# A change to a kernel

A Trainium2 kernel in raw Bass. Each change is traced through the code before it is run; then its result is given, and at the end why.

## The inputs

From the reference program:

~~~python
D_MODEL = 1024
BATCH = 1
SEQ = 256
DEPTH = 2
N_A_LAYERS = DEPTH // 2
N_B_LAYERS = DEPTH - N_A_LAYERS
N_DENSE_LAYERS = (DEPTH + 1) // 2
N_MOE_LAYERS = DEPTH // 2
MLA_HEADS = 8
MLA_NOPE = 64
MLA_ROPE = 32
MLA_V = 64
MLA_QK = MLA_NOPE + MLA_ROPE
MLA_Q_LORA = 384
MLA_KV_LORA = 256
ROPE_BASE = 10000.0
SB_HEADS = 16
SB_KV_HEADS = 4
SB_GROUP = SB_HEADS // SB_KV_HEADS
SB_HEAD_DIM = 64
D_FF = 2816
N_EXPERTS = 8
TOP_K = 2
D_FF_EXPERT = 2816
PLE_DIM = 256
Q_BLOCK = 128
EPS = 1e-6
kernel_name = "yoco_mla_stickbreaking_moe_ple"
~~~

The reference program's inputs, by name, type and shape:

~~~text
x: float32 [1, 256, 1024]
p: float32 [2, 1, 256, 256]
positions: int32 [1, 256]
norm_attn_a: float32 [1, 1024]
w_a_in: float32 [1, 1024, 672]
norm_q_lat: float32 [1, 384]
norm_kv_lat: float32 [1, 256]
w_q_up: float32 [1, 384, 768]
w_kv_up: float32 [1, 256, 1024]
qk_norm_q: float32 [1, 96]
qk_norm_k: float32 [1, 96]
w_a_out: float32 [1, 512, 1024]
norm_kv_shared: float32 [1024]
w_kv_shared: float32 [1024, 512]
norm_attn_b: float32 [1, 1024]
w_q_b: float32 [1, 1024, 1024]
w_o_b: float32 [1, 1024, 1024]
norm_ffn: float32 [2, 1024]
w_ffn_gu: float32 [1, 1024, 5632]
w_ffn_down: float32 [1, 2816, 1024]
w_router: float32 [1, 1024, 8]
w_exp_gu: float32 [1, 8, 1024, 5632]
w_exp_down: float32 [1, 8, 2816, 1024]
norm_ple: float32 [2, 1024]
w_ple_gate: float32 [2, 1024, 1024]
w_ple_up: float32 [2, 256, 1024]
~~~

## The kernel

This version passes the check below. Parts that the changes do not touch are left out, as marked.

~~~python
from contextlib import ExitStack
import math
import numpy as np
import concourse.bass as bass
from concourse import mybir
F32 = mybir.dt.float32
F32R = mybir.dt.float32r
I32 = mybir.dt.int32
ALU = mybir.AluOpType
ACT = mybir.ActivationFunctionType
AX = mybir.AxisListType
P = 128
D = 1024
T = 256
NT = T // P
KD = D // P
EPS = 1e-6
HA, NOPE, ROPE, VD = 8, 64, 32, 64
HALF = ROPE // 2
QK = NOPE + ROPE
QL, KVL = 384, 256
NLAT = (QL + KVL) // P
ROPE_BASE = 10000.0
HB, G, HD = 16, 4, 64
FF = 2816
GW = 256
NG = FF // GW
# ... lines 28 to 32 left out
NSPLIT = 3
NEG = -1.0e30
G_ATTN_A, G_FFN, G_PLE, G_KVS, G_ATTN_B, G_LAT = 0, 8, 24, 40, 48, 56
NGAIN = G_LAT + NLAT
def ring_plan():
    order = [("a_in", u) for u in range(3)] + [("q_up", 0), ("q_up", 1), ("kv_up", 0)]
    order += [("a_out", u) for u in range(2)]
    def swiglu(gu, down):
        units = []
        for g in range(NG):
            units += [(gu, 2 * g), (gu, 2 * g + 1)]
            if g:
# ... lines 45 to 51 stand in the diff
    expert = swiglu("gu", "down")
# ... lines 53 to 55 left out
def build(nc, a, out):
    order, expert_units, tail, FRONT = ring_plan()
    UNITS = len(expert_units)
    place = {k: i for i, k in enumerate(order)}
# ... lines 60 to 62 left out
    def sb(name, shape, dt=F32, stack=None):
        return (stack or es).enter_context(nc.sbuf_tensor(name, shape, dt))
    def sem(name):
        return es.enter_context(nc.semaphore(name))
    ps = es.enter_context(nc.psum_tensor("ps", [P, 8, 512], F32))
    ring = sb("ring", [P, NSLOT, SLOT])
    h = sb("h", [P, NT, D])
    hs = sb("hs", [P, NT, D])
    hnT = sb("hnT", [P, KD, T])
    junk = sb("junk", [P, D])
    ident = sb("ident", [P, P])
    lower = sb("lower", [P, P])
    before = sb("before", [P, P])
# ... lines 76 to 79 left out
    gains_raw = sb("gains_raw", [NGAIN, P])
    gainT = sb("gainT", [P, NGAIN])
    pT = sb("pT", [P, 2, 2, T])
# ... lines 83 to 89 stand in the diff
    maskA = sb("maskA", [P, 3 * P], F32, ph)
    gq = sb("gq", [P, 2, QK], F32, ph)
    pos_i = sb("pos_i", [P, NT], I32, ph)
# ... lines 93 to 98 left out
    lat_sq = sb("lat_sq", [P, 2, NT], F32, ph)
    lat_rstd = sb("lat_rstd", [P, 2, NT], F32, ph)
# ... lines 101 to 105 left out
    qk_sq = sb("qk_sq", [P, 2, NT, HA], F32, ph)
    qk_rstd = sb("qk_rstd", [P, 2, NT, HA], F32, ph)
# ... lines 108 to 116 left out
    oTA = sb("oTA", [P, 4, T], F32, ph)
    ph.close()
    ph = ExitStack()
# ... lines 120 to 126 left out
    d_high = sb("d_high", [P, 2, T], F32R, dense_parts)
    d_low = sb("d_low", [P, 2, T], F32R, dense_parts)
# ... lines 129 to 153 left out
    last = ExitStack()
# ... lines 155 to 159 left out
    ph = ExitStack()
    sig0 = sb("sig0", [P, NT, D], F32, ph)
    ph.close()
    sig = (sig0, sig1)
    ph = ExitStack()
    hnT2 = sb("hnT2", [P, KD, T], F32, ph)
    negT = sb("negT", [P, P], F32, ph)
# ... lines 167 to 181 stand in the diff
    a_ready, lat_sq_done, lat_scaled, lat_T, latT_done = map(
        sem, ("a_ready", "lat_sq_done", "lat_scaled", "lat_T", "latT_done"))
    q_done, kv_done, kpe_spread, qkv_copied, qk_ready = map(
        sem, ("q_done", "kv_done", "kpe_spread", "qkv_copied", "qk_ready"))
    qk_T, qT_done, kT_done = map(sem, ("qk_T", "qT_done", "kT_done"))
    sc_ready, sc_read, exp_done, probs_ready, probs_T, probsT_done, oA_ready, oTA_done, a_out_ready, o_b_ready = map(
# ... lines 188 to 197 stand in the diff
        sem, ("lg_ready", "top_done", "gexp_done", "picked_done", "pos_ready", "route_done"))
    e_pick, e_pick_g, e_pickT, e_pickT_done, e_xg, e_xg_full, e_xg_high, e_xg_low, e_gu_half, e_gu, e_silu_done, e_act_done = map(
        sem, ("e_pick", "e_pick_g", "e_pickT", "e_pickT_done", "e_xg", "e_xg_full", "e_xg_high", "e_xg_low", "e_gu_half", "e_gu", "e_silu_done", "e_act_done"))
    e_T, e_high_done, e_low_done, e_down, e_y_low, e_y_high, e_scat, e_added = map(
        sem, ("e_T", "e_high_done", "e_low_done", "e_down", "e_y_low", "e_y_high", "e_scat", "e_added"))
# ... lines 203 to 205 left out
    def view(pos, k, n):
        return slot_of_unit(pos)[:, 0:k * n].rearrange("p (k n) -> p k n", k=k)
# ... lines 208 to 212 left out
    DENSE = place[("ffn_gu", 0)]
# ... lines 214 to 219 left out
    def arrivals(units, slot, first=0):
        return sum(16 * (2 if name in TWO_LOADS else 1) for i, (name, _) in enumerate(units) if (first + i) % NSLOT == slot)
    def landed_wait(eng, pos, n=None, units=expert_units):
# ... lines 223 to 228 left out
    def unit_dma(sp_, name, u, pos, e=None):
# ... lines 230 to 243 left out
        elif name == "down":
            w = a["w_exp_down"][0, bass.ds(e, 1)].rearrange("e k n -> (e k) n")
            dst, src = view(pos, 2, D), rows(w, 2 * u, 2 * u + 2)
        else:
            w, per, n, kk = src3[name]
            k0, k1 = per * u, min(per * (u + 1), kk)
            dst, src = view(pos, k1 - k0, n), rows(w, k0, k1)
            if name in TWO_LOADS:
                for k in range(2):
                    sp_.dma_start(dst[:, k:k + 1], src[:, k:k + 1]).then_inc(landed[pos % NSLOT], 16)
                return
# ... lines 255 to 281 stand in the diff
            unit_dma(sp_, *order[pos], pos)
        def next_loads(n, units, e=None):
            for i, (name, u) in enumerate(units):
                sp_.wait_ge(low_done, n * UNITS + (UNITS + i - NSLOT + 1))
# ... lines 286 to 310 left out
        def link(ins):
            chain[0] += 1
            ins.then_inc(pool_chain, 1)
            pool.wait_ge(pool_chain, chain[0])
# ... lines 315 to 318 left out
        link(pool.affine_select(out=lower[:], in_=ones[:], compare_op=ALU.is_ge, fill=0.0, base=0,
                                pattern=[[-1, P]], channel_multiplier=1))
# ... lines 321 to 338 left out
    def _(act):
        chain = [0]
        def link(ins):
            chain[0] += 1
            ins.then_inc(act_chain, 1)
            act.wait_ge(act_chain, chain[0])
        def load_ln_exp():
            act.preload_act_table_set("natural_log_exp_and_others")
        def rsqrt_seed(r, dst):
# ... lines 348 to 390 stand in the diff
               .then_inc(qkv_copied, 1)
        act.wait_ge(kv_done, 1)
        for t in range(NT):
# ... lines 394 to 400 stand in the diff
        def highs(dst, i):
            for c in range(4):
                act.wait_ge(hn_ready, 4 * i + c + 1)
                t, half = c // 2, c % 2
                act.copy(dst[:, 4 * half:4 * half + 4, t * P:(t + 1) * P], hnT[:, 4 * half:4 * half + 4, t * P:(t + 1) * P]).then_inc(hn_high_done, 1)
        scale = 1.0 / math.sqrt(QK)
# ... lines 407 to 446 left out
        for g in range(NG):
# ... lines 448 to 456 left out
            for f in range(2):
                act.wait_ge(d_act_done, 2 * g + f + 1)
                if g:
                    act.wait_ge(d_down, g)
                act.copy(d_high[:, f, :], d_h[:, f, :]).then_inc(d_high_done, 1)
            high(3 * g + 4 if g < NG - 1 else UNITS - 1)
# ... lines 463 to 495 stand in the diff
            act.activation(gexp[:, t, :], lg[:, t, :], ACT.Exp, bias=ntop[:, t:t + 1]).then_inc(gexp_done, 1)
        def xg_high_part(k):
            act.wait_ge(e_xg_full, k + 1)
            act.copy(xg_high[:], junk[:].rearrange("p (k n) -> p k n", k=KD)).then_inc(e_xg_high, 1)
# ... lines 500 to 541 left out
                act.reg_add(passes, passes, 1)
# ... lines 543 to 555 stand in the diff
        def link(ins):
            chain[0] += 1
            ins.then_inc(dve_chain, 1)
            dve.wait_ge(dve_chain, chain[0])
# ... lines 560 to 578 left out
                link(dve.tensor_scalar(r, r, math.pi / 2, None, ALU.add))
# ... lines 580 to 587 stand in the diff
                n = src.shape[1]
                ins = dve.tensor_scalar(mean_sq[:, r, c:c + n], src, 1.0 / width, EPS, ALU.mult, ALU.add)
                c += n
            ins.then_inc(mean_ready, 1)
        def refine(r, y):
            m, w = mean_sq[:, r, 0:y.shape[1]], newton[:, 0:y.shape[1]]
            dve.wait_ge(seed_ready, r + 1)
            link(dve.tensor_tensor(w, y, y, ALU.mult))
# ... lines 596 to 622 stand in the diff
            dve.tensor_copy(kpe[:, t, :], ps[:, 2 * t + 1, KVL:KVL + ROPE]).then_inc(lat_scaled, 1)
        dve.wait_ge(lat_scaled, NT)
        dve.tensor_copy(qk[:, 1, :, :, NOPE:], bc(kpe[:, :, :].unsqueeze(2), [P, NT, HA, ROPE])).then_inc(kpe_spread, 1)
# ... lines 626 to 632 left out
        for w in range(2):
            dve.wait_ge(qkv_copied, 2 * w + 2)
            for t in range(NT):
# ... lines 636 to 643 stand in the diff
            x = qk[:, w].rearrange("p t h c -> p (t h) c")
            link(dve.tensor_tensor(x, x, bc(qk_rstd[:, w].rearrange("p t h -> p (t h)").unsqueeze(2), [P, NT * HA, QK]), ALU.mult))
# ... lines 646 to 677 left out
        for j in range(5):
            if j < 4:
# ... lines 680 to 689 stand in the diff
            dve.tensor_tensor(w_low[:, i % NSPLIT, :], slot_of_unit(pos), w_high[:, i % NSPLIT, :].bitcast(F32), ALU.subtract)\
               .then_inc(low_done, 1)
        def lows(high_part, dst, i):
            for c in range(4):
                dve.wait_ge(hn_high_done, 4 * i + c + 1)
# ... lines 695 to 702 stand in the diff
        for g in range(NG):
            if g < NG - 1:
                low(3 * g + 2)
            for f in range(2):
# ... lines 707 to 709 left out
                dve.tensor_tensor(d_h[:, f, :], d_silu[:, f, :], ps[:, 5 + 2 * f, 0:T], ALU.mult).then_inc(d_act_done, 1)
            if g < NG - 1:
                low(3 * g + 3)
            for f in range(2):
# ... lines 714 to 731 stand in the diff
            ins = dve.tensor_copy(kTB[HD:2 * HD, g, :], src)
        ins.then_inc(kTB_done, 1)
# ... lines 734 to 768 stand in the diff
# ... lines 769 to 786 left out
        link(dve.scalar_tensor_tensor(out=slot_of[:, :, 0:E], in0=ps[:, 1, 0:NT * E].rearrange("p (t e) -> p t e", t=NT), scalar=1.0,
                                      in1=picked[:], op0=ALU.add, op1=ALU.mult))
# ... lines 789 to 845 left out
        with dve.Fori(0, E) as e:
            many = dve.value_load(counts[0:1, bass.ds(e, 1)], min_val=0, max_val=T)
            with dve.If(many > CAP):
# ... lines 849 to 852 left out
# ... lines 853 to 890 stand in the diff
            nk = min(3, KD - 3 * u)
            w = view(pos, nk, QL + KVL + ROPE)
            for kk in range(nk):
                k = 3 * u + kk
                for t in range(NT):
                    lhsT = hnT[:, k, t * P:(t + 1) * P]
# ... lines 897 to 904 stand in the diff
# ... lines 905 to 944 left out
        for j in range(4):
# ... lines 946 to 958 left out
            for hh in range(2):
# ... lines 960 to 963 left out
# ... lines 964 to 984 stand in the diff
            pe.matmul(out, high_l, low_r, start=False, stop=False)
            return pe.matmul(out, low_l, high_r, start=False, stop=last)
        def parts(i, k, n):
            return [w[:, i % NSPLIT, 0:k * n].rearrange("p (k n) -> p k n", k=k) for w in (w_high, w_low)]
        def d_gate_up(i, u, g):
            pe.wait_ge(low_done, i + 1)
            wh, wl = parts(i, 4, 2 * GW)
            for f in range(2):
                if u == 0 and g:
                    pe.wait_ge(d_act_done, 2 * (g - 1) + f + 1)
                for s in range(2):
                    cols = slice(s * GW + f * P, s * GW + (f + 1) * P)
# ... lines 997 to 1000 left out
                if u == 0 and f == 1:
                    ins.then_inc(d_gu_half, 1)
                if u == 1:
                    ins.then_inc(d_gu if f else d_gu_first, 1)
# ... lines 1005 to 1069 stand in the diff
                for par in range(2):
                    r = slice(par * HD, (par + 1) * HD)
                    pe.matmul(ps[:, par, t * 256:(t + 1) * 256], kTB[r, g, t * P:(t + 1) * P], qTB[r, 2 * g:2 * g + 2, t * P:(t + 1) * P],
                              start=True, stop=True)
            for par in range(2):
                r = slice(par * HD, (par + 1) * HD)
                ins = pe.matmul(ps[:, 2 + par, 0:256], kTB[r, g, 0:P], qTB[r, 2 * g:2 * g + 2, P:T], start=True, stop=True)
# ... lines 1077 to 1083 stand in the diff
                pe.matmul(ps[:, 6, par * 256:(par + 1) * 256], lower[:], s[:, 1024 + par * 256:1024 + (par + 1) * 256], start=True, stop=False)
                ins = pe.matmul(ps[:, 6, par * 256:(par + 1) * 256], ones[:], s[:, par * 512 + 256:(par + 1) * 512], start=False, stop=True)
            ins.then_inc(sum_ready, 1)
        def heads(g):
# ... lines 1088 to 1094 stand in the diff
                pe.matmul(ps[r, 7, 0:256], vt[0], s[:, par * 512:par * 512 + 256], start=True, stop=True)
                pe.matmul(ps[r, 7, 256:512], vt[1], s[:, par * 512 + 256:(par + 1) * 512], start=True, stop=False)
                ins = pe.matmul(ps[r, 7, 256:512], vt[0], s[:, 1024 + par * 256:1024 + (par + 1) * 256], start=False, stop=True)
# ... lines 1098 to 1114 stand in the diff
        for t in range(NT):
# ... lines 1116 to 1195 left out
        with pe.Fori(0, E) as e:
            many = pe.value_load(counts[0:1, bass.ds(e, 1)], min_val=0, max_val=T)
            with pe.If(many > CAP):
                n = pe.snap(passes)
                gather(n + 1)
# ... lines 1201 to 1224 stand in the diff
        "w_router", "w_exp_gu", "w_exp_down", "norm_ple", "w_ple_gate", "w_ple_up"]
# ... lines 1226 to 1239 left out
~~~

## The check

Each version is built for the chip and then run in the instruction-level simulator with its race detector on. The run must end, and the outputs must be finite and agree with the reference within bounds. A version can fail by a data race, a semaphore race, a deadlock, NaN or inf, wrong values, a read of memory that it has not written, or a refusal by the build. The simulator fills memory that was never written with NaN and refuses most reads of bytes that still belong to an earlier tile.

## Change 1, to the kernel above

~~~diff
--- before.py
+++ after.py
@@ -45,7 +45,7 @@
                 units.append((down, g - 1))
         return units + [(down, NG - 1)]
     order += swiglu("ffn_gu", "ffn_down")
-    order += [("ple_gate0", u) for u in range(4)] + [("ple_up0", 0)]
+    order += [("ple_up0", 0)] + [("ple_gate0", u) for u in range(4)]
     order += [("kv_shared", u) for u in range(2)] + [("q_b", u) for u in range(4)]
     order += [("o_b", u) for u in range(4)]
     front = len(order)
@@ -83,7 +83,7 @@
     wr = sb("wr", [P, KD, E])
     sumsq = sb("sumsq", [P, 6, NT])
     rstd = sb("rstd", [P, 6, NT])
-    mean_sq = sb("mean_sq", [P, 8, 2 * NT * HA])
+    mean_sq = sb("mean_sq", [P, 6 * NT + 2, 2 * NT * HA])
     newton = sb("newton", [P, 2 * NT * HA])
     ph = ExitStack()
     p_in = sb("p_in", [P, 2, NT, 256], F32, ph)
@@ -167,15 +167,16 @@
     qTB = sb("qTB", [P, KD, T], F32, ph)
     kTB = sb("kTB", [P, G, T], F32, ph)
     vB = sb("vB", [P, NT, G * HD], F32, ph)
-    zm = sb("zm", [P, 2, 1536], F32, ph)
-    sp = sb("sp", [P, 2, 1536], F32, ph)
+    zm = sb("zm", [P, 3, 1536], F32, ph)
+    sp = sb("sp", [P, 3, 1536], F32, ph)
     oTB = sb("oTB", [P, KD, T], F32, ph)
     ph.close()
-    x_in, gains_in, qkg_in, pos_in, p_inS, wr_in = map(sem, ("x_in", "gains_in", "qkg_in", "pos_in", "p_arrived", "wr_in"))
+    x_in = [sem(f"x_in{t}") for t in range(NT)]
+    gains_in, qkg_in, pos_in, p_inS, wr_in = map(sem, ("gains_in", "qkg_in", "pos_in", "p_arrived", "wr_in"))
     landed = [sem(f"landed{i}") for i in range(NSLOT)]
     pool_chain, dve_chain, act_chain = map(sem, ("pool_chain", "dve_chain", "act_chain"))
     ident_ready, consts_ready, masks_b_ready = map(sem, ("ident_ready", "consts_ready", "masks_b_ready"))
-    small_T, pT_done = map(sem, ("small_T", "pT_done"))
+    gains_T, gains_read, p_T, pT_done = map(sem, ("gains_T", "gains_read", "p_T", "pT_done"))
     sq_done, mean_ready, seed_ready, hs_done, hT_done, hnT_done, h_updated = map(
         sem, ("sq_done", "mean_ready", "seed_ready", "hs_done", "hT_done", "hnT_done", "h_updated"))
     angles_done, trig_done = map(sem, ("angles_done", "trig_done"))
@@ -188,10 +189,10 @@
         sem, ("sc_ready", "sc_read", "exp_done", "probs_ready", "probs_T", "probsT_done", "oA_ready", "oTA_done", "a_out_ready", "o_b_ready"))
     high_done, low_done = map(sem, ("high_done", "low_done"))
     hn_ready, hn_high_done, hn_low_done = map(sem, ("hn_ready", "hn_high_done", "hn_low_done"))
-    d_gu_half, d_gu_first, d_gu, d_silu_done, d_act_done, d_high_done, d_low_done, d_down = map(
-        sem, ("d_gu_half", "d_gu_first", "d_gu", "d_silu_done", "d_act_done", "d_high_done", "d_low_done", "d_down"))
-    gate_ready, up_ready, sig_done = map(sem, ("gate_ready", "up_ready", "sig_done"))
-    kv_ready, qB_ready, kTB_done, vB_done, qTB_done = map(sem, ("kv_ready", "qB_ready", "kTB_done", "vB_done", "qTB_done"))
+    d_gu_half, d_gu_first, d_gu, d_silu_done, d_act_done, d_high_done, d_low_done, d_down, d_sum_ready = map(
+        sem, ("d_gu_half", "d_gu_first", "d_gu", "d_silu_done", "d_act_done", "d_high_done", "d_low_done", "d_down", "d_sum_ready"))
+    gate_ready, gate1_used, up_ready, sig_done = map(sem, ("gate_ready", "gate1_used", "up_ready", "sig_done"))
+    k_ready, v_ready, qB_ready, kTB_done, vB_done, qTB_done = map(sem, ("k_ready", "v_ready", "qB_ready", "kTB_done", "vB_done", "qTB_done"))
     z_ready, zm_done, ln_done, sp_done, sum_ready, w_done, att_done, oB_ready, oTB_done = map(
         sem, ("z_ready", "zm_done", "ln_done", "sp_done", "sum_ready", "w_done", "att_done", "oB_ready", "oTB_done"))
     lg_ready, top_done, gexp_done, picked_done, pos_ready, route_done = map(
@@ -255,27 +256,43 @@
         sp_.dma_start(dst, src).then_inc(landed[pos % NSLOT], 16)
     def released(name, u):
         return {
-            "a_in": (a_ready, u + 1), "q_up": (q_done, 1), "kv_up": (kv_done, 1), "a_out": (a_out_ready, u + 1),
-            "ffn_gu": (d_gu if u % 2 else d_gu_half, u // 2 + 1), "ffn_down": (d_down, u + 1), "ple_gate0": (gate_ready, u + 1),
-            "ple_up0": (up_ready, 1), "kv_shared": (kv_ready, 2), "q_b": (qB_ready, 4), "o_b": (o_b_ready, u + 1),
+            "a_in": (a_ready, u + 1), "q_up": (q_done, 1), "kv_up": (kv_done, 1), "a_out": (a_out_ready, NT),
+            "ffn_gu": (d_gu if u % 2 else d_gu_half, u // 2 + 1), "ffn_down": (d_down, u + 1), "ple_gate0": (gate_ready, NT),
+            "ple_up0": (up_ready, NT), "kv_shared": (v_ready, NT), "q_b": (qB_ready, 4), "o_b": (o_b_ready, NT),
             "gu": (e_gu if u % 2 else e_gu_half, u // 2 + 1), "down": (e_down, u + 1),
-            "ple_up1": (up_ready, 2), "ple_gate1": (gate_ready, 5 + u),
+            "ple_up1": (up_ready, 2 * NT), "ple_gate1": (gate1_used, u + 1),
         }[name]
     def bc(ap, shape):
         return ap.to_broadcast(shape)
     def banks(b0, b1):
         return ps[:, b0:b1, :].rearrange("p b n -> p (b n)")
     block = es.enter_context(nc.Block())
-    RS_NORM, RS_LAT, RS_QK = (0, 3, 4, 5, 6, 7), 1, 2
+    R_LAT, R_QK = NT, NT + 1
+    def norm_bank(k, t):
+        return 2 if k == 3 and t else 4 + 2 * t
+    def r_norm(k, t):
+        return NT * k + t + (2 if k else 0)
     G_PICK = 5
     def epos(name, u):
         return FRONT + eplace[(name, u)]
     @block.sync
     def _(sp_):
         for t in range(NT):
-            sp_.dma_start(h[:, t, :], a["x"][0, t * P:(t + 1) * P, :]).then_inc(x_in, 16)
+            sp_.dma_start(h[:, t, :], a["x"][0, t * P:(t + 1) * P, :]).then_inc(x_in[t], 16)
+        for i, (w, n, r0) in enumerate((
+            ("norm_attn_a", 8, G_ATTN_A), ("norm_ffn", 16, G_FFN), ("norm_ple", 16, G_PLE), ("norm_attn_b", 8, G_ATTN_B),
+            ("norm_q_lat", 3, G_LAT), ("norm_kv_lat", 2, G_LAT + 3),
+        )):
+            sp_.dma_start(gains_raw[r0:r0 + n, :], a[w].rearrange("l (k d) -> (l k) d", d=P)).then_inc(gains_in, 16)
+        sp_.dma_start(gains_raw[G_KVS:G_KVS + 8, :], a["norm_kv_shared"].rearrange("(k d) -> k d", d=P)).then_inc(gains_in, 16)
+        sp_.dma_start(pos_i[:, :], a["positions"].rearrange("b (t p) -> p (b t)", p=P), allow_slow_non_contiguous=True).then_inc(pos_in, 16)
         for u in range(6):
             unit_dma(sp_, *order[u], u)
+        sp_.dma_start(gq[:, 0, :], a["qk_norm_q"].to_broadcast([P, QK])).then_inc(qkg_in, 16)
+        sp_.dma_start(gq[:, 1, :], a["qk_norm_k"].to_broadcast([P, QK])).then_inc(qkg_in, 16)
+        for i in range(2):
+            sp_.dma_start(p_in[:, i], a["p"][i, 0].rearrange("(t p) c -> p t c", p=P)).then_inc(p_inS, 16)
+        sp_.dma_start(wr[:, :, :], a["w_router"][0].rearrange("(k p) e -> p k e", p=P)).then_inc(wr_in, 16)
         for pos in range(6, FRONT):
             if pos >= NSLOT:
                 sp_.wait_ge(*raw_free(pos - NSLOT))
@@ -348,43 +365,33 @@
             act.wait_ge(mean_ready, r + 1)
             link(act.activation(dst, mean_sq[:, r, 0:dst.shape[1]], ACT.Ln))
             act.activation(dst, dst, ACT.Exp, scale=-0.5).then_inc(seed_ready, 1)
+        def norm_tile(k, t):
+            if k == 0:
+                act.wait_ge(x_in[t], 16)
+            elif k < 5:
+                act.wait_ge(h_updated, 2 * (k - 1) + t + 1)
+            if NT * k + t:
+                act.wait_ge(sq_done, NT * k + t)
+            act.activation(junk[:], h[:, t, :], ACT.Square, accum_out=sumsq[:, k, t:t + 1]).then_inc(sq_done, 1)
+            rsqrt_seed(r_norm(k, t), rstd[:, k, t:t + 1])
         def norm(k):
             for t in range(NT):
-                if k == 0:
-                    act.wait_ge(x_in, 16 * NT)
-                elif k <= 4:
-                    act.wait_ge(h_updated, 2 * (k - 1) + t + 1) if k != 4 else act.wait_ge(h_updated, 6 + t + 1)
-                if NT * k + t:
-                    act.wait_ge(sq_done, NT * k + t)
-                act.activation(junk[:], h[:, t, :], ACT.Square, accum_out=sumsq[:, k, t:t + 1]).then_inc(sq_done, 1)
-            rsqrt_seed(RS_NORM[k], rstd[:, k, :])
-        for i, (w, n, r0) in enumerate((
-            ("norm_attn_a", 8, G_ATTN_A), ("norm_ffn", 16, G_FFN), ("norm_ple", 16, G_PLE), ("norm_attn_b", 8, G_ATTN_B),
-            ("norm_q_lat", 3, G_LAT), ("norm_kv_lat", 2, G_LAT + 3),
-        )):
-            act.dma_start(gains_raw[r0:r0 + n, :], a[w].rearrange("l (k d) -> (l k) d", d=P)).then_inc(gains_in, 16)
-        act.dma_start(gains_raw[G_KVS:G_KVS + 8, :], a["norm_kv_shared"].rearrange("(k d) -> k d", d=P)).then_inc(gains_in, 16)
-        act.dma_start(pos_i[:, :], a["positions"].rearrange("b (t p) -> p (b t)", p=P), allow_slow_non_contiguous=True).then_inc(pos_in, 16)
-        act.dma_start(gq[:, 0, :], a["qk_norm_q"].to_broadcast([P, QK])).then_inc(qkg_in, 16)
-        act.dma_start(gq[:, 1, :], a["qk_norm_k"].to_broadcast([P, QK])).then_inc(qkg_in, 16)
-        for i in range(2):
-            act.dma_start(p_in[:, i], a["p"][i, 0].rearrange("(t p) c -> p t c", p=P)).then_inc(p_inS, 16)
-        act.dma_start(wr[:, :, :], a["w_router"][0].rearrange("(k p) e -> p k e", p=P)).then_inc(wr_in, 16)
+                norm_tile(k, t)
         load_ln_exp()
         norm(0)
         act.wait_ge(angles_done, 1)
         act.activation(sincos[:].rearrange("p s t i -> p (s t i)"), red[:].rearrange("p s t i -> p (s t i)"), ACT.Sin).then_inc(trig_done, 1)
         load_ln_exp()
-        for i in range(2):
-            act.wait_ge(small_T, 2 + i)
-            act.copy(pT[:, i].rearrange("p c t -> p (c t)"), ps[:, 1 + i, :]).then_inc(pT_done, 1)
         act.wait_ge(a_ready, 3)
         for t in range(NT):
             if t:
                 act.wait_ge(lat_sq_done, 2)
             act.activation(junk[:, 0:QL], ps[:, 2 * t, 0:QL], ACT.Square, accum_out=lat_sq[:, 0, t:t + 1]).then_inc(lat_sq_done, 1)
             act.activation(junk[:, QL:QL + KVL], ps[:, 2 * t + 1, 0:KVL], ACT.Square, accum_out=lat_sq[:, 1, t:t + 1]).then_inc(lat_sq_done, 1)
-        rsqrt_seed(RS_LAT, lat_rstd[:].rearrange("p a t -> p (a t)"))
+        rsqrt_seed(R_LAT, lat_rstd[:].rearrange("p a t -> p (a t)"))
+        for i in range(2):
+            act.wait_ge(p_T, i + 1)
+            act.copy(pT[:, i].rearrange("p c t -> p (c t)"), ps[:, 6 + i, :]).then_inc(pT_done, 1)
         act.wait_ge(q_done, 1)
         for t in range(NT):
             act.copy(qk[:, 0, t].rearrange("p (b h) c -> p b (h c)", b=2), ps[:, 2 * t:2 * t + 2, 0:4 * QK])\
@@ -394,7 +401,7 @@
             kv = banks(4 + 2 * t, 6 + 2 * t).rearrange("p (h c) -> p h c", c=NOPE + VD)
             act.copy(qk[:, 1, t, :, 0:NOPE], kv[:, :, 0:NOPE])
             act.copy(va[:, t], kv[:, :, NOPE:]).then_inc(qkv_copied, 1)
-        rsqrt_seed(RS_QK, qk_rstd[:].rearrange("p a t h -> p (a t h)"))
+        rsqrt_seed(R_QK, qk_rstd[:].rearrange("p a t h -> p (a t h)"))
         act.wait_ge(qk_T, 4)
         for j in range(4):
             act.copy(qkT[:, 0, 2 * j:2 * j + 2, :].rearrange("p h t -> p (h t)"), ps[0:QK, j, :]).then_inc(qT_done, 1)
@@ -463,33 +470,35 @@
         load_ln_exp()
         norm(2)
         act.preload_act_table(ACT.Sigmoid)
-        def sigmoids(i):
-            act.wait_ge(gate_ready, 4 * i + 4)
-            for t in range(NT):
-                act.activation(sig[i][:, t, :], banks(4 * i + 2 * t, 4 * i + 2 * t + 2), ACT.Sigmoid).then_inc(sig_done, 1)
-        sigmoids(0)
-        load_ln_exp()
-        norm(3)
-        act.wait_ge(kv_ready, 2)
+        def sigmoid(i, t):
+            act.wait_ge(gate_ready, 2 * i + t + 1)
+            act.activation(sig[i][:, t, :], banks(4 + 2 * t, 6 + 2 * t), ACT.Sigmoid).then_inc(sig_done, 1)
+        for t in range(NT):
+            sigmoid(0, t)
+            load_ln_exp()
+            norm_tile(3, t)
+            if t == 0:
+                act.preload_act_table(ACT.Sigmoid)
+        act.wait_ge(v_ready, NT)
         act.copy(vB[:].rearrange("p t d -> p (t d)"), ps[:, 1, :]).then_inc(vB_done, 1)
         for b in range(4):
             act.wait_ge(qB_ready, b + 1)
             act.mul(qTB[:, 2 * b:2 * b + 2, :].rearrange("p c t -> p (c t)"), ps[:, 4 + b, :], HD ** -0.5).then_inc(qTB_done, 1)
         def soft(g):
             act.wait_ge(zm_done, g + 1)
-            if g >= 2:
-                act.wait_ge(oB_ready, g - 1)
-            link(act.activation(sp[:, g % 2], zm[:, g % 2], ACT.Abs))
-            link(act.activation(sp[:, g % 2], sp[:, g % 2], ACT.Exp, scale=-1.0))
-            act.activation(sp[:, g % 2], sp[:, g % 2], ACT.Ln, bias=1.0).then_inc(ln_done, 1)
+            if g >= 3:
+                act.wait_ge(oB_ready, g - 2)
+            link(act.activation(sp[:, g % 3], zm[:, g % 3], ACT.Abs))
+            link(act.activation(sp[:, g % 3], sp[:, g % 3], ACT.Exp, scale=-1.0))
+            act.activation(sp[:, g % 3], sp[:, g % 3], ACT.Ln, bias=1.0).then_inc(ln_done, 1)
         def weights_of(g):
             act.wait_ge(w_done, g + 1)
-            act.activation(sp[:, g % 2], zm[:, g % 2], ACT.Exp).then_inc(att_done, 1)
-        for g in range(G + 1):
-            if g < G:
-                soft(g)
-            if g:
-                weights_of(g - 1)
+            act.activation(sp[:, g % 3], zm[:, g % 3], ACT.Exp).then_inc(att_done, 1)
+        for step in range(G + 2):
+            if step >= 2:
+                weights_of(step - 2)
+            if step < G:
+                soft(step)
         norm(4)
         act.wait_ge(top_done, 1)
         for t in range(NT):
@@ -543,13 +552,15 @@
         n = act.snap(passes)
         high(2, n, tail)
         load_ln_exp()
-        act.wait_ge(e_added, n * 2)
-        norm(5)
+        for t in range(NT):
+            act.wait_ge(e_added, n * 2 - (1 - t))
+            norm_tile(5, t)
         act.preload_act_table(ACT.Sigmoid)
         high(3, n, tail)
         highs(hn_high, 1)
         high(4, n, tail)
-        sigmoids(1)
+        for t in range(NT):
+            sigmoid(1, t)
     @block.vector
     def _(dve):
         chain = [0]
@@ -580,8 +591,9 @@
         rf = red[:].rearrange("p s t i -> p (s t i)")
         PIF = 3.1415925
         dve.tensor_scalar(rf, rf, PIF, -PIF, ALU.min, ALU.max).then_inc(angles_done, 1)
-        dve.wait_ge(small_T, 1)
-        link(dve.tensor_copy(gainT[:], ps[:, 0, 0:NGAIN]))
+        dve.wait_ge(gains_T, 1)
+        dve.tensor_copy(gainT[:], ps[:, 0, 0:NGAIN]).then_inc(gains_read, 1)
+        dve.wait_ge(gains_read, 1)
         def means(r, parts):
             c = 0
             for src, width in parts:
@@ -596,27 +608,38 @@
             link(dve.tensor_tensor(w, w, m, ALU.mult))
             link(dve.tensor_scalar(w, w, -0.5, 1.5, ALU.mult, ALU.add))
             link(dve.tensor_tensor(y, y, w, ALU.mult))
-        def norm(k, gain, dst=hnT, gain2=None, signal=hnT_done):
-            dve.wait_ge(sq_done, NT * (k + 1))
-            means(RS_NORM[k], ((sumsq[:, k, :], D),))
-            refine(RS_NORM[k], rstd[:, k, :])
-            for t in range(NT):
+        def norm(k, gain, update, dst=hnT, gain2=None, signal=hnT_done):
+            def root(t):
+                refine(r_norm(k, t), rstd[:, k, t:t + 1])
                 dve.tensor_scalar(hs[:, t, :], h[:, t, :], rstd[:, k, t:t + 1], None, ALU.mult).then_inc(hs_done, 1)
-            for t in range(NT):
+            def mean(t):
+                dve.wait_ge(sq_done, NT * k + t + 1)
+                means(r_norm(k, t), ((sumsq[:, k, t:t + 1], D),))
+            def turned(t):
                 for half in range(2):
                     f = 2 * t + half
                     dve.wait_ge(hT_done, 4 * k + f + 1)
-                    src = ps[:, 4 + f, :].rearrange("p (c n) -> p c n", c=4)
+                    src = ps[:, norm_bank(k, t) + half, :].rearrange("p (c n) -> p c n", c=4)
                     for d, g in ((dst, gain), (hnT2, gain2)):
                         if g is None:
                             continue
                         gg = bc(gainT[:, g + 4 * half:g + 4 * half + 4].unsqueeze(2), [P, 4, P])
                         ins = dve.tensor_tensor(d[:, 4 * half:4 * half + 4, t * P:(t + 1) * P], src, gg, ALU.mult)
                     ins.then_inc(signal, 1)
-        norm(0, G_ATTN_A)
+            update(0)
+            mean(0)
+            root(0)
+            update(1)
+            mean(1)
+            turned(0)
+            root(1)
+            turned(1)
+        def no_update(t):
+            pass
+        norm(0, G_ATTN_A, no_update)
         dve.wait_ge(lat_sq_done, 2 * NT)
-        means(RS_LAT, ((lat_sq[:, 0, :], QL), (lat_sq[:, 1, :], KVL)))
-        refine(RS_LAT, lat_rstd[:].rearrange("p a t -> p (a t)"))
+        means(R_LAT, ((lat_sq[:, 0, :], QL), (lat_sq[:, 1, :], KVL)))
+        refine(R_LAT, lat_rstd[:].rearrange("p a t -> p (a t)"))
         for t in range(NT):
             dve.tensor_scalar(lat[:, t, 0:QL], ps[:, 2 * t, 0:QL], lat_rstd[:, 0, t:t + 1], None, ALU.mult)
             dve.tensor_scalar(lat[:, t, QL:], ps[:, 2 * t + 1, 0:KVL], lat_rstd[:, 1, t:t + 1], None, ALU.mult)
@@ -636,8 +659,8 @@
                 sq = sq_heads[:].rearrange("p (h c) -> p h c", c=QK)
                 link(dve.tensor_tensor(sq, qk[:, w, t], qk[:, w, t], ALU.mult))
                 link(dve.tensor_reduce(qk_sq[:, w, t, :], sq, AX.X, ALU.add))
-        means(RS_QK, ((qk_sq[:].rearrange("p a t h -> p (a t h)"), QK),))
-        refine(RS_QK, qk_rstd[:].rearrange("p a t h -> p (a t h)"))
+        means(R_QK, ((qk_sq[:].rearrange("p a t h -> p (a t h)"), QK),))
+        refine(R_QK, qk_rstd[:].rearrange("p a t h -> p (a t h)"))
         dve.wait_ge(qkg_in, 32)
         dve.wait_ge(trig_done, 1)
         for w in range(2):
@@ -680,10 +703,11 @@
                 mask_max(j)
             if j:
                 normalise(j - 1)
-        def add_to_h(ready, count):
-            dve.wait_ge(ready, count)
-            for t in range(NT):
+        def add_to_h(ready):
+            def update(t):
+                dve.wait_ge(ready, t + 1)
                 dve.tensor_tensor(h[:, t, :], h[:, t, :], banks(2 * t, 2 * t + 2), ALU.add).then_inc(h_updated, 1)
+            return update
         def low(i, n=None, units=None):
             pos = DENSE + i if n is None else FRONT + i
             dve.wait_ge(high_done, i + 1 if n is None else n * UNITS + (UNITS + i + 1))
@@ -695,8 +719,7 @@
                 t, half = c // 2, c % 2
                 at = (slice(None), slice(4 * half, 4 * half + 4), slice(t * P, (t + 1) * P))
                 dve.tensor_tensor(dst[at], hnT[at], high_part[at].bitcast(F32), ALU.subtract).then_inc(hn_low_done, 1)
-        add_to_h(a_out_ready, 2)
-        norm(1, G_FFN, signal=hn_ready)
+        norm(1, G_FFN, add_to_h(a_out_ready), signal=hn_ready)
         lows(dn_high, dn_low, 0)
         low(0)
         low(1)
@@ -714,18 +737,16 @@
                 dve.wait_ge(d_high_done, 2 * g + f + 1)
                 dve.tensor_tensor(d_low[:, f, :], d_h[:, f, :], d_high[:, f, :].bitcast(F32), ALU.subtract).then_inc(d_low_done, 1)
             low(3 * g + 4 if g < NG - 1 else UNITS - 1)
-        add_to_h(d_down, NG)
-        norm(2, G_PLE)
+        norm(2, G_PLE, add_to_h(d_sum_ready))
         def ple(i):
-            dve.wait_ge(up_ready, i + 1)
-            for t in range(NT):
+            def update(t):
+                dve.wait_ge(up_ready, 2 * i + t + 1)
                 dve.wait_ge(sig_done, 2 * i + t + 1)
-                b = 4 - 4 * i + 2 * t
-                link(dve.tensor_tensor(sig[i][:, t, :], sig[i][:, t, :], banks(b, b + 2), ALU.mult))
+                link(dve.tensor_tensor(sig[i][:, t, :], sig[i][:, t, :], banks(2 * t, 2 * t + 2), ALU.mult))
                 dve.tensor_tensor(h[:, t, :], h[:, t, :], sig[i][:, t, :], ALU.add).then_inc(h_updated, 1)
-        ple(0)
-        norm(3, G_ATTN_B, hnT, G_KVS)
-        dve.wait_ge(kv_ready, 1)
+            return update
+        norm(3, G_ATTN_B, ple(0), hnT, G_KVS)
+        dve.wait_ge(k_ready, NT)
         for g in range(G):
             src = ps[HD * (g % 2):HD * (g % 2) + HD, 0, (g // 2) * T:(g // 2 + 1) * T]
             dve.tensor_copy(kTB[0:HD, g, :], src)
@@ -734,35 +755,34 @@
         dve.wait_ge(masks_b_ready, 1)
         def mask_z(g):
             dve.wait_ge(z_ready, g + 1)
-            if g >= 2:
-                dve.wait_ge(att_done, g - 1)
-            dve.tensor_tensor(zm[:, g % 2, 0:1024].rearrange("p (b q) -> p b q", q=P), banks(0, 2).rearrange("p (b q) -> p b q", q=P),
+            if g >= 3:
+                dve.wait_ge(att_done, g - 2)
+            dve.tensor_tensor(zm[:, g % 3, 0:1024].rearrange("p (b q) -> p b q", q=P), banks(0, 2).rearrange("p (b q) -> p b q", q=P),
                               bc(negT[:].unsqueeze(1), [P, 8, P]), ALU.add)
-            dve.tensor_copy(zm[:, g % 2, 1024:].rearrange("p (b q) -> p b q", b=2), ps[:, 2:4, 0:256]).then_inc(zm_done, 1)
+            dve.tensor_copy(zm[:, g % 3, 1024:].rearrange("p (b q) -> p b q", b=2), ps[:, 2:4, 0:256]).then_inc(zm_done, 1)
         def softplus(g):
             dve.wait_ge(ln_done, g + 1)
-            dve.scalar_tensor_tensor(out=sp[:, g % 2], in0=zm[:, g % 2], scalar=0.0, in1=sp[:, g % 2],
+            dve.scalar_tensor_tensor(out=sp[:, g % 3], in0=zm[:, g % 3], scalar=0.0, in1=sp[:, g % 3],
                                      op0=ALU.max, op1=ALU.add).then_inc(sp_done, 1)
         def log_weights(g):
             dve.wait_ge(sum_ready, g + 1)
-            dve.tensor_tensor(zm[:, g % 2, :], zm[:, g % 2, :], banks(4, 7), ALU.subtract).then_inc(w_done, 1)
+            dve.tensor_tensor(zm[:, g % 3, :], zm[:, g % 3, :], banks(4, 7), ALU.subtract).then_inc(w_done, 1)
         def out_heads(g):
             dve.wait_ge(oB_ready, g + 1)
             for t in range(NT):
                 ins = dve.tensor_copy(oTB[:, 2 * g:2 * g + 2, t * P:(t + 1) * P],
                                       ps[:, 7, t * 256:(t + 1) * 256].rearrange("p (c q) -> p c q", c=2))
             ins.then_inc(oTB_done, 1)
-        for g in range(G + 1):
-            if g < G:
-                mask_z(g)
-            if g:
-                log_weights(g - 1)
-            if g < G:
-                softplus(g)
-            if g:
-                out_heads(g - 1)
-        add_to_h(o_b_ready, 4)
-        norm(4, G_FFN + 8)
+        for step in range(G + 2):
+            if step >= 2:
+                log_weights(step - 2)
+            if step < G:
+                mask_z(step)
+            if 1 <= step <= G:
+                softplus(step - 1)
+            if step >= 2:
+                out_heads(step - 2)
+        norm(4, G_FFN + 8, add_to_h(o_b_ready))
         dve.wait_ge(lg_ready, 1)
         link(dve.tensor_copy(lg[:].rearrange("p t e -> p (t e)"), ps[:, 0, 0:NT * E]))
         for t in range(NT):
@@ -853,38 +873,37 @@
                 dve.reg_add(passes, passes, 1)
         n = dve.snap(passes)
         low(2, n)
-        norm(5, G_PLE + 8, signal=hn_ready)
+        norm(5, G_PLE + 8, no_update, signal=hn_ready)
         low(3, n)
         lows(hn_high, hn_low, 1)
         low(4, n)
-        ple(1)
+        for t in range(NT):
+            ple(1)(t)
     @block.tensor
     def _(pe):
         def wait_unit(pos):
             landed_wait(pe, pos)
         pe.wait_ge(ident_ready, 1)
         pe.wait_ge(gains_in, 16 * 7)
-        pe.transpose(ps[:, 0, 0:NGAIN], gains_raw[:, :], ident[0:NGAIN, 0:NGAIN]).then_inc(small_T, 1)
-        pe.wait_ge(p_inS, 32)
-        for i in range(2):
-            for c in range(2):
-                for t in range(NT):
-                    ins = pe.transpose(ps[:, 1 + i, c * T + t * P:c * T + (t + 1) * P], p_in[:, i, t, c * P:(c + 1) * P], ident[:])
-            ins.then_inc(small_T, 1)
+        pe.transpose(ps[:, 0, 0:NGAIN], gains_raw[:, :], ident[0:NGAIN, 0:NGAIN]).then_inc(gains_T, 1)
+        def turn_tile(k, t):
+            pe.wait_ge(hs_done, NT * k + t + 1)
+            for half in range(2):
+                for c in range(4):
+                    kk = 4 * half + c
+                    ins = pe.transpose(ps[:, norm_bank(k, t) + half, c * P:(c + 1) * P], hs[:, t, kk * P:(kk + 1) * P], ident[:])
+                ins.then_inc(hT_done, 1)
+        def wait_turned(k, t):
+            if k in (1, 5):
+                pe.wait_ge(hn_low_done, (0 if k == 1 else 4) + 2 * t + 2)
+            else:
+                pe.wait_ge(hnT_done, 4 * k + 2 * t + 2 - (4 if k > 1 else 0))
         def norm(k):
             for t in range(NT):
-                pe.wait_ge(hs_done, NT * k + t + 1)
-                for half in range(2):
-                    for c in range(4):
-                        kk = 4 * half + c
-                        ins = pe.transpose(ps[:, 4 + 2 * t + half, c * P:(c + 1) * P], hs[:, t, kk * P:(kk + 1) * P], ident[:])
-                    ins.then_inc(hT_done, 1)
-            if k in (1, 5):
-                pe.wait_ge(hn_low_done, 4 * (1 if k == 1 else 2))
-            else:
-                pe.wait_ge(hnT_done, 4 * (k + 1) - (4 if k > 1 else 0))
+                turn_tile(k, t)
+            wait_turned(k, NT - 1)
         norm(0)
-        pe.wait_ge(pT_done, 2)
+        pe.wait_ge(gains_read, 1)
         for u in range(3):
             pos = place[("a_in", u)]
             wait_unit(pos)
@@ -897,8 +916,16 @@
                     pe.matmul(ps[:, 2 * t, 0:QL], lhsT, w[:, kk, 0:QL], start=(k == 0), stop=(k == KD - 1))
                     ins = pe.matmul(ps[:, 2 * t + 1, 0:KVL + ROPE], lhsT, w[:, kk, QL:], start=(k == 0), stop=(k == KD - 1))
             ins.then_inc(a_ready, 1)
+        pe.wait_ge(p_inS, 32)
+        for i in range(2):
+            for c in range(2):
+                for t in range(NT):
+                    ins = pe.transpose(ps[:, 6 + i, c * T + t * P:c * T + (t + 1) * P], p_in[:, i, t, c * P:(c + 1) * P], ident[:])
+            ins.then_inc(p_T, 1)
         for t in range(NT):
             pe.wait_ge(lat_scaled, t + 1)
+            if t:
+                pe.wait_ge(pT_done, 2)
             for c in range(NLAT):
                 b = 4 + 2 * t + c // 4
                 ins = pe.transpose(ps[:, b, (c % 4) * P:(c % 4 + 1) * P], lat[:, t, c * P:(c + 1) * P], ident[:])
@@ -964,21 +991,19 @@
                 pe.matmul(o[:, P:], va[:, 0, hd, :], pt[:, P:2 * P], start=True, stop=False)
                 ins = pe.matmul(o[:, P:], va[:, 1, hd, :], pt[:, 2 * P:], start=False, stop=True)
             ins.then_inc(oA_ready, 1)
-        def project(name, units, src, nk, ready):
-            for u in range(units):
-                pos = place[(name, u)]
-                wait_unit(pos)
-                w = view(pos, 2, D)
-                for kk in range(2):
-                    k = 2 * u + kk
-                    for t in range(NT):
-                        for half in range(2):
-                            ins = pe.matmul(ps[:, 2 * t + half, :], src[:, k, t * P:(t + 1) * P], w[:, kk, half * 512:(half + 1) * 512],
-                                            start=(k == 0), stop=(k == nk - 1))
-                ins.then_inc(ready, 1)
+        def project_tile(name, t, b0, src, nk, ready):
+            for k in range(nk):
+                pos = place[(name, k // 2)]
+                if t == 0 and k % 2 == 0:
+                    wait_unit(pos)
+                for half in range(2):
+                    ins = pe.matmul(ps[:, b0 + half, :], src[:, k, t * P:(t + 1) * P], view(pos, 2, D)[:, k % 2, half * 512:(half + 1) * 512],
+                                    start=(k == 0), stop=(k == nk - 1))
+            ins.then_inc(ready, 1)
         pe.wait_ge(sc_read, 8)
         pe.wait_ge(oTA_done, 2)
-        project("a_out", 2, oTA, 4, a_out_ready)
+        for t in range(NT):
+            project_tile("a_out", t, 2 * t, oTA, 4, a_out_ready)
         norm(1)
         def passes3(out, high_l, low_l, high_r, low_r, first, last):
             pe.matmul(out, high_l, high_r, start=first, stop=False)
@@ -1005,65 +1030,70 @@
         def d_down_part(i, g):
             pe.wait_ge(low_done, i + 1)
             wh, wl = parts(i, 2, D)
-            for f in range(2):
-                pe.wait_ge(d_low_done, 2 * g + f + 1)
+            def product(f, t, last=False):
+                tok = slice(t * P, (t + 1) * P)
+                for half in range(2):
+                    cols = slice(half * 512, (half + 1) * 512)
+                    ins = passes3(ps[:, 2 * t + half, :], d_high[:, f, tok], d_low[:, f, tok], wh[:, f, cols], wl[:, f, cols],
+                                  g == 0 and f == 0, last)
+                return ins
+            if g < NG - 1:
+                for f in range(2):
+                    pe.wait_ge(d_low_done, 2 * g + f + 1)
+                    for t in range(NT):
+                        ins = product(f, t)
+                ins.then_inc(d_down, 1)
+            else:
+                pe.wait_ge(d_low_done, 2 * NG)
                 for t in range(NT):
-                    tok = slice(t * P, (t + 1) * P)
-                    for half in range(2):
-                        cols = slice(half * 512, (half + 1) * 512)
-                        ins = passes3(ps[:, 2 * t + half, :], d_high[:, f, tok], d_low[:, f, tok], wh[:, f, cols], wl[:, f, cols],
-                                      g == 0 and f == 0, g == NG - 1 and f == 1)
-            ins.then_inc(d_down, 1)
+                    product(0, t)
+                    product(1, t, last=True).then_inc(d_sum_ready, 1)
         for i, (name, u) in enumerate(order[DENSE:DENSE_END]):
             if name == "ffn_gu":
                 d_gate_up(i, u % 2, u // 2)
             else:
                 d_down_part(i, u)
-        def ple_up(i, w, b0):
-            for t in range(NT):
-                for half in range(2):
-                    for c in range(2):
-                        ins = pe.matmul(ps[:, b0 + 2 * t + half, :], pT[:, i, c, t * P:(t + 1) * P], w[:, c, half * 512:(half + 1) * 512],
-                                        start=(c == 0), stop=(c == 1))
+        def ple_up(i, w, t):
+            for half in range(2):
+                for c in range(2):
+                    ins = pe.matmul(ps[:, 2 * t + half, :], pT[:, i, c, t * P:(t + 1) * P], w[:, c, half * 512:(half + 1) * 512],
+                                    start=(c == 0), stop=(c == 1))
             ins.then_inc(up_ready, 1)
-        norm(2)
-        for u in range(4):
-            wait_unit(place[("ple_gate0", u)])
-            w = view(place[("ple_gate0", u)], 2, D)
-            for kk in range(2):
-                k = 2 * u + kk
-                for t in range(NT):
-                    for half in range(2):
-                        ins = pe.matmul(ps[:, 2 * t + half, :], hnT[:, k, t * P:(t + 1) * P], w[:, kk, half * 512:(half + 1) * 512],
-                                        start=(k == 0), stop=(k == KD - 1))
-            ins.then_inc(gate_ready, 1)
         wait_unit(place[("ple_up0", 0)])
-        ple_up(0, view(place[("ple_up0", 0)], 2, D), 4)
-        norm(3)
+        for t in range(NT):
+            pe.wait_ge(h_updated, 2 + t + 1)
+            ple_up(0, view(place[("ple_up0", 0)], 2, D), t)
+            turn_tile(2, t)
+        for t in range(NT):
+            wait_turned(2, t)
+            project_tile("ple_gate0", t, 4 + 2 * t, hnT, KD, gate_ready)
         pkv = [place[("kv_shared", u)] for u in range(2)]
-        pe.wait_ge(sig_done, 2)
-        wait_unit(pkv[0])
-        wait_unit(pkv[1])
-        for c in range(2):
+        pqb = [place[("q_b", u)] for u in range(4)]
+        for t in range(NT):
+            turn_tile(3, t)
+            wait_turned(3, t)
+            tok = slice(t * P, (t + 1) * P)
+            for pos in (pkv if t == 0 else ()):
+                wait_unit(pos)
+            for c in range(2):
+                for k in range(KD):
+                    ins = pe.matmul(ps[:, 0, c * T + t * P:c * T + (t + 1) * P], view(pkv[k // 4], 4, 512)[:, k % 4, c * P:(c + 1) * P],
+                                    hnT2[:, k, tok], start=(k == 0), stop=(k == KD - 1))
+            ins.then_inc(k_ready, 1)
             for k in range(KD):
-                ins = pe.matmul(ps[:, 0, c * T:(c + 1) * T], view(pkv[k // 4], 4, 512)[:, k % 4, c * P:(c + 1) * P], hnT2[:, k, :],
+                ins = pe.matmul(ps[:, 1, t * 256:(t + 1) * 256], hnT2[:, k, tok], view(pkv[k // 4], 4, 512)[:, k % 4, 256:512],
                                 start=(k == 0), stop=(k == KD - 1))
-        ins.then_inc(kv_ready, 1)
-        for t in range(NT):
-            for k in range(KD):
-                ins = pe.matmul(ps[:, 1, t * 256:(t + 1) * 256], hnT2[:, k, t * P:(t + 1) * P], view(pkv[k // 4], 4, 512)[:, k % 4, 256:512],
-                                start=(k == 0), stop=(k == KD - 1))
-        ins.then_inc(kv_ready, 1)
-        pqb = [place[("q_b", u)] for u in range(4)]
-        for u in range(4):
-            wait_unit(pqb[u])
-        for c in range(KD):
-            for k in range(KD):
-                ins = pe.matmul(ps[:, 4 + c // 2, (c % 2) * T:(c % 2 + 1) * T], view(pqb[k // 2], 2, D)[:, k % 2, c * P:(c + 1) * P],
-                                hnT[:, k, :], start=(k == 0), stop=(k == KD - 1))
-            if c % 2:
-                ins.then_inc(qB_ready, 1)
+            ins.then_inc(v_ready, 1)
+            for pos in (pqb if t == 0 else ()):
+                wait_unit(pos)
+            for c in range(KD):
+                for k in range(KD):
+                    ins = pe.matmul(ps[:, 4 + c // 2, (c % 2) * T + t * P:(c % 2) * T + (t + 1) * P],
+                                    view(pqb[k // 2], 2, D)[:, k % 2, c * P:(c + 1) * P], hnT[:, k, tok], start=(k == 0), stop=(k == KD - 1))
+                if t and c % 2:
+                    ins.then_inc(qB_ready, 1)
         def z_scores(g):
+            pe.wait_ge(qTB_done, g + 1)
             if g:
                 pe.wait_ge(zm_done, g)
             for t in range(NT):
@@ -1077,7 +1107,11 @@
             ins.then_inc(z_ready, 1)
         def key_sums(g):
             pe.wait_ge(sp_done, g + 1)
-            s = sp[:, g % 2]
+            if g:
+                pe.wait_ge(w_done, g)
+            else:
+                pe.wait_ge(qTB_done, 4)
+            s = sp[:, g % 3]
             for par in range(2):
                 pe.matmul(ps[:, 4 + par, :], lower[:], s[:, par * 512:(par + 1) * 512], start=True, stop=True)
             for par in range(2):
@@ -1088,7 +1122,7 @@
             pe.wait_ge(att_done, g + 1)
             if g:
                 pe.wait_ge(oTB_done, g)
-            s = sp[:, g % 2]
+            s = sp[:, g % 3]
             vt = [vB[:, t, g * HD:(g + 1) * HD] for t in range(NT)]
             for par in range(2):
                 r = slice(par * HD, (par + 1) * HD)
@@ -1098,17 +1132,17 @@
             ins.then_inc(oB_ready, 1)
         pe.wait_ge(kTB_done, 1)
         pe.wait_ge(vB_done, 1)
-        pe.wait_ge(qTB_done, 4)
-        for g in range(G + 1):
-            if g < G:
-                z_scores(g)
-            if g:
-                heads(g - 1)
-            if g < G:
-                key_sums(g)
+        for step in range(G + 2):
+            if step < G:
+                z_scores(step)
+            if step >= 2:
+                heads(step - 2)
+            if 1 <= step <= G:
+                key_sums(step - 1)
         pe.wait_ge(oTB_done, G)
         pe.wait_ge(zm_done, G)
-        project("o_b", 4, oTB, KD, o_b_ready)
+        for t in range(NT):
+            project_tile("o_b", t, 2 * t, oTB, KD, o_b_ready)
         norm(4)
         pe.wait_ge(wr_in, 16)
         pe.wait_ge(h_updated, 8)
@@ -1201,24 +1235,29 @@
                 expert_pass(n, n + 1, None)
                 pe.reg_add(passes, passes, 1)
         n = pe.snap(passes)
-        pe.wait_ge(e_added, n * 2)
         pe.wait_ge(high_done, n * UNITS + (UNITS + 1))
         landed_wait(pe, FRONT, n, tail)
-        ple_up(1, view(FRONT, 2, D), 0)
-        norm(5)
+        pe.wait_ge(e_added, n * 2)
+        for t in range(NT):
+            ple_up(1, view(FRONT, 2, D), t)
+            turn_tile(5, t)
+        wait_turned(5, NT - 1)
         for u in range(4):
             i = tplace[("ple_gate1", u)]
             pe.wait_ge(low_done, n * UNITS + (UNITS + i + 1))
             wh, wl = parts(i, 2, D)
-            for kk in range(2):
-                k = 2 * u + kk
-                for t in range(NT):
-                    tok = slice(t * P, (t + 1) * P)
+            for t in range(NT):
+                tok = slice(t * P, (t + 1) * P)
+                for kk in range(2):
+                    k = 2 * u + kk
                     for half in range(2):
                         cols = slice(half * 512, (half + 1) * 512)
                         ins = passes3(ps[:, 4 + 2 * t + half, :], hn_high[:, k, tok], hn_low[:, k, tok], wh[:, kk, cols], wl[:, kk, cols],
                                       k == 0, k == KD - 1)
-            ins.then_inc(gate_ready, 1)
+                if u == 3:
+                    ins.then_inc(gate_ready, 1)
+            if u < 3:
+                ins.then_inc(gate1_used, 1)
     es.close()
 _INS = ["x", "p", "positions", "norm_attn_a", "w_a_in", "norm_q_lat", "norm_kv_lat", "w_q_up", "w_kv_up", "qk_norm_q", "qk_norm_k",
         "w_a_out", "norm_kv_shared", "w_kv_shared", "norm_attn_b", "w_q_b", "w_o_b", "norm_ffn", "w_ffn_gu", "w_ffn_down",
~~~

### Trace

1. Hunks in order.
 - `order`: `ple_up0` goes ahead of `ple_gate0` in the ring.
 - `mean_sq` gets `6 * NT + 2` = 14 rows.
 - `zm` and `sp` get three slots. `x_in` becomes a list. `small_T` becomes `gains_T`, `gains_read`, `p_T`. `d_sum_ready` and `gate1_used` are new; `kv_ready` becomes `k_ready`, `v_ready`.
 - `released` gets new counts. The rows become `R_LAT`, `R_QK`, `r_norm`, with `norm_bank` for the transposes.
 - SP now issues the small loads.
 - ACT: per-tile norm, later `pT` copies from banks 6 and 7, per-tile sigmoid, three-slot attention, split `e_added` wait.
 - DVE: norm pipelined with `update(t)`, three-slot attention.
 - PE: `turn_tile`, `project_tile`, a per-tile last down product, per-tile kv and q_b, a deeper attention pipeline, a reordered tail.

2. Ring. Both kv_shared units are held until `(v_ready, NT)`, and the q_b units are awaited in the t=0 trip, before `v_ready` 2. So 2+4 = 6 units must be resident. Is the ring that deep? `for u in range(6): unit_dma(...)` issues six loads with no slot wait, in the passing code also, so NSLOT is at least 6. q_b 3 at position p then waits at the nearest for p-6, which is ple_gate0 3, released by `gate_ready` 2 earlier in PE order. ple_gate0 needs four at once. No cycle.

3. Rows and seeds. `r_norm(0,t)` is 0, 1; lat 2; qk 3; `r_norm(1,t)` is 4, 5; `r_norm(5,1)` = 10+1+2 = 13, the last of 14 rows. ACT issues seeds and DVE issues means in that same order, so `seed_ready` r+1 and `mean_ready` r+1 name the right event. In the middle, k=3: ACT waits `h_updated` 5 then 6; norms 1 and 2 give 4 and `ple(0)` gives 5 and 6. k=4 waits 7, 8. DVE runs update(0), mean(0), root(0) before update(1), and ACT seeds tile 0 before waiting for tile 1. No cycle.

4. Startup. The gains transpose fills bank 0; DVE copies it with `.then_inc(gains_read, 1)`, and PE waits that before a_in writes banks 0-3. DVE waits it too before using `gainT`. The p transposes go to banks 6 and 7 after `wait_turned(0, 1)`, `hnT_done` 4, so tile 1's read of those banks is over. The lat transposes of t=0 use 4 and 5; t=1 uses 6 and 7 after `pT_done` 2. ACT's copies come after the lat seed, which needs only DVE's lat means. The moved DMAs carry no waits, and the counts 112, 32 and 32 are full totals.

5. Turn counts. k=2: `hnT_done` 6, 8. k=3: 10, 12. k=4, t=1: 16. Norm 1 signals `hn_ready`, hence the minus 4. k=1 and k=5 wait `hn_low_done` 4 and 8. All meet the producers.

6. Last down product. `d_down` now stops at 10, one per g below NG-1. Does a printed wait ask for 11? ACT's `act.wait_ge(d_down, g)` reaches 10 at g=10. `released("ffn_down", 10)` would be 11. SP calls `raw_free`, whose body is left out, as is the body of `high`; the printed `next_loads` frees raw slots by `low_done`. Inside the dense phase unit 32 is last, and a three-deep reuse looks back at most to unit 29. The cross to the expert units is in left-out lines. No printed wait needs 11.

7. Its PSUM use. At g=10 `first` is false, so banks 0-3 go on accumulating; tile 0's products end in banks 0, 1 and inc `d_sum_ready`, while tile 1 writes 2, 3. DVE reads only `banks(2 * t, 2 * t + 2)`. The Trainium skill's PSUM page puts the collision at bank and quadrant, so these are apart. PE reuses 0, 1 after `h_updated` 3 and 2, 3 after 4.

8. PLE 0. The gate of t writes 4+2t after `wait_turned(2, t)`. ACT's tables alternate: Sigmoid, ln/exp, Sigmoid, ln/exp, each ahead of its user. `turn_tile(3, 0)` overwrites banks 4, 5 after `hs_done` 7, which follows `sig_done` 1. `turn_tile(3, 1)` uses 2, 3, read by update(1) before `hs_done` 8.

9. Suspicion: q_b of t=0 writes banks 6, 7 while ACT may still be in `sigmoid(0, 1)` on them. PE has passed `hnT_done` 10, signalled by DVE's `turned(0)`. DVE runs `update(1)` first, and that holds `dve.wait_ge(sig_done, 2 * i + t + 1)` = 2. Ordered.

10. Suspicion: `sig0` and `hnT2` are each first in a stack opened at the same place, 8192 bytes each, so they share bytes. `turned(0)` writes `hnT2` while tile 1 still uses `sig0`? `update(1)` comes earlier on DVE, and mean(1) waits `sq_done` 8, which ACT gives only after `h_updated` 6. The last read of `sig0` is complete by then.

11. kv and q_b halves. Each group runs from start to stop alone, so clearing a bank's bits never cuts an open sum, and finished data stay. DVE waits `k_ready` 2, ACT `v_ready` 2, and `qB_ready` b+1 is raised only at t=1, c odd. Norm 3 writes tile 1 columns after PE has read tile 0 columns.

12. Attention, all steps.
 - PE: z0; z1, ks0; z2, h0, ks1; z3, h1, ks2; h2, ks3; h3.
 - DVE: m0; m1, s0; w0, m2, s1, o0; w1, m3, s2, o1; w2, s3, o2; w3, o3.
 - ACT: soft0; soft1; wt0, soft2; wt1, soft3; wt2; wt3.
 ks1 needs `sp_done` 2 (s1, after m2, needing z2) and `w_done` 1: both come earlier. h1 needs `att_done` 2 and `oTB_done` 1. It runs through.

13. Slot reuse. `mask_z(3)` takes slot 0 after `att_done` 1; `soft(3)` takes it after `oB_ready` 1. `key_sums(1)` rewrites banks 4-6 after `w_done` 1, and `key_sums(0)` after `qTB_done` 4. z0 reads chunk 0 after `qTB_done` 1, and banks 0-3 were freed by `kTB_done`, `vB_done` and the norm 3 turn. `zm` and `sp` grow 12288 bytes together; the total cannot be formed.

14. Tail. `ple_up1` gives `up_ready` 3, 4; the last gate unit gives `gate_ready` 3, 4, matching `sigmoid(1, t)`. `gate1_used` reaches 3; the fourth gate unit has no successor. `ple_up` uses 0-3 after `e_added` n*2, the gate 4-7 after `hn_low_done` 8. ACT's Square of tile 0 starts at `e_added` n*2-1; the lines that raise `e_added`, in which tile order, and any user of `junk` then, are left out.

15. Weighing. The riskiest new access is q_b's t=0 write to banks 6, 7, closed by `sig_done` 2 inside `update(1)` ahead of `turned(0)`; beside it stands the `sig0`/`hnT2` overlap, closed by the same order. Residual doubt sits in unprinted users of `d_down` and `e_added`. The forecast is a pass.

Verdict before the run: it passes the check (chance of passing: 77 in 100).

### Result

The version passed the check.

## Why change 1 passed

A near version failed with a semaphore race:

~~~text
SemaphoreRace: Activation (I-1172) waits for semaphore $100 x_in >= 16, which can be met by SP (I-52) (incremented it to 16) and also by SP (I-53) (incremented it to 32): on hardware the wait may pass after either.
~~~

From that version to this one:

~~~diff
--- before.py
+++ after.py
@@ -172,5 +172,6 @@
     oTB = sb("oTB", [P, KD, T], F32, ph)
     ph.close()
-    x_in, gains_in, qkg_in, pos_in, p_inS, wr_in = map(sem, ("x_in", "gains_in", "qkg_in", "pos_in", "p_arrived", "wr_in"))
+    x_in = [sem(f"x_in{t}") for t in range(NT)]
+    gains_in, qkg_in, pos_in, p_inS, wr_in = map(sem, ("gains_in", "qkg_in", "pos_in", "p_arrived", "wr_in"))
     landed = [sem(f"landed{i}") for i in range(NSLOT)]
     pool_chain, dve_chain, act_chain = map(sem, ("pool_chain", "dve_chain", "act_chain"))
@@ -278,5 +279,5 @@
     def _(sp_):
         for t in range(NT):
-            sp_.dma_start(h[:, t, :], a["x"][0, t * P:(t + 1) * P, :]).then_inc(x_in, 16)
+            sp_.dma_start(h[:, t, :], a["x"][0, t * P:(t + 1) * P, :]).then_inc(x_in[t], 16)
         for i, (w, n, r0) in enumerate((
             ("norm_attn_a", 8, G_ATTN_A), ("norm_ffn", 16, G_FFN), ("norm_ple", 16, G_PLE), ("norm_attn_b", 8, G_ATTN_B),
@@ -367,5 +368,5 @@
         def norm_tile(k, t):
             if k == 0:
-                act.wait_ge(x_in, 16 * (t + 1))
+                act.wait_ge(x_in[t], 16)
             elif k < 5:
                 act.wait_ge(h_updated, 2 * (k - 1) + t + 1)
~~~

The place most easily broken is the start. The old ACT code waited `16 * NT`, the total of both loads of `x`, before squaring anything. The new `norm_tile(0, t)` squares `h[:, t, :]` as soon as tile t lands, so it needs a count that only that tile's load can meet. `x_in = [sem(f"x_in{t}") for t in range(NT)]` with `.then_inc(x_in[t], 16)` and `act.wait_ge(x_in[t], 16)` gives one: each semaphore has one producer.

The near version kept one `x_in` and waited `16 * (t + 1)`. Its message names the t = 0 wait, `x_in >= 16`, which SP's I-52 or I-53, likely the two loads of `x`, can meet. That rule comes from the message. The Trainium skill's DMA page agrees: engines of one DMA finish independently, so two in flight on one semaphore can fill a count before the first has landed, and it advises one semaphore per in-flight slot. The Square of tile 0 could then read bytes not yet landed on a chip (not run).

The later counts `h_updated` 3 before `ple_up` of tile 0 and `sig_done` 2 before the q_b products write banks 6 and 7 are raised by compute instructions; the lines that raise `e_added` are left out.

The trace in hindsight. The forecast was right, but no step tested the risk that the near version shows. Step 1 lists only "`x_in` becomes a list"; step 4 totals the moved small loads as 112, 32 and 32 and leaves out the per-tile waits on `x`. Steps 9 and 10 carried the verdict, and their counts hold: `sig_done` 2 and `sq_done` 8 come inside DVE's norm 3 before the accesses in doubt. Steps 2, 6 and 14 leaned on left-out lines (ring depth, the body of `raw_free`, the raising of `e_added`); in the simulator the pass settles those doubts for this run, and for the chip it settles nothing.

To carry over. When a wait on the total of several DMAs is split into per-tile waits, check that each tile's DMA has its own semaphore, or that each later load on a shared one is ordered after the loads that the wait counts or after the wait itself: otherwise a partial count on a shared one can be met by another tile's load.
